# A change to a kernel

A Trainium2 kernel in raw Bass. Each change is traced through the code before it is run; then its result is given, and at the end why.

## The inputs

From the reference program:

~~~python
D_MODEL = 2048
BATCH = 1
SEQ = 256
DEPTH = 1
N_ATTN_HEADS = 8
HEAD_DIM = 128
ATTN_WIDTH = N_ATTN_HEADS * HEAD_DIM
POOL_WIDTH = D_MODEL - ATTN_WIDTH
POOL_WINDOWS = (2, 4, 8, 16)
N_POOL_GROUPS = len(POOL_WINDOWS)
POOL_GROUP_DIM = POOL_WIDTH // N_POOL_GROUPS
MIX_WIDTH = ATTN_WIDTH + POOL_WIDTH
IN_PROJ_WIDTH = 3 * ATTN_WIDTH + POOL_WIDTH
MOBA_BLOCK = 256
MOBA_TOPK = 3
Q_CHUNK = 32
ROT_DIM = HEAD_DIM // 4
ROPE_THETA = 500000.0
D_FF = 5632
EPS = 1e-6
NEG_INF = -1e30
MAX_POS_OFFSET = 1024
kernel_name = "hymba_moba_pool_macaron_layer"
_drawn_inputs = setup_inputs
def setup_inputs(seed: int = 0) -> dict:
    key = jax.random.key(seed)
    ks = jax.random.split(key, 20)
    f32 = jnp.float32
    def normal(k, shape, fan_in):
        return jax.random.normal(k, shape, f32) * (fan_in ** -0.5)
    def gain(k, shape):
        return 1.0 + 0.02 * jax.random.normal(k, shape, f32)
    x = jax.random.normal(ks[0], (BATCH, SEQ, D_MODEL), f32)
    offsets = jax.random.randint(ks[1], (BATCH, 1), 0, MAX_POS_OFFSET, dtype=jnp.int32)
    positions = (jnp.arange(SEQ, dtype=jnp.int32)[None, :] + offsets).astype(jnp.int32)
    return {
        "x": x,
        "positions": positions,
        "norm_ffn1": gain(ks[2], (DEPTH, D_MODEL)),
        "w1_gate": normal(ks[3], (DEPTH, D_MODEL, D_FF), D_MODEL),
        "w1_up": normal(ks[4], (DEPTH, D_MODEL, D_FF), D_MODEL),
        "w1_down": normal(ks[5], (DEPTH, D_FF, D_MODEL), D_FF),
        "norm_mix": gain(ks[6], (DEPTH, D_MODEL)),
        "w_in": normal(ks[7], (DEPTH, D_MODEL, IN_PROJ_WIDTH), D_MODEL),
        "pool_w": normal(ks[8], (DEPTH, N_POOL_GROUPS, POOL_GROUP_DIM, POOL_GROUP_DIM), POOL_GROUP_DIM),
        "pool_scale": 1.0 + 0.1 * jax.random.normal(ks[9], (DEPTH, POOL_WIDTH), f32),
        "w_out": normal(ks[10], (DEPTH, MIX_WIDTH, D_MODEL), MIX_WIDTH),
        "norm_ffn2": gain(ks[11], (DEPTH, D_MODEL)),
        "w2_gate": normal(ks[12], (DEPTH, D_MODEL, D_FF), D_MODEL),
        "w2_up": normal(ks[13], (DEPTH, D_MODEL, D_FF), D_MODEL),
        "w2_down": normal(ks[14], (DEPTH, D_FF, D_MODEL), D_FF),
        "norm_final": gain(ks[15], (D_MODEL,)),
    }
def setup_inputs(seed=0):
    import zlib
    import numpy as np
    out = dict(_drawn_inputs(seed))
    spreads = {}
    factors = {'norm_ffn1': 6.471, 'norm_mix': 5.027, 'norm_ffn2': 8.0, 'norm_final': 2.747}
    for name, (base, spread) in spreads.items():
        noise = np.random.default_rng([zlib.crc32(name.encode()), seed]).standard_normal(out[name].shape)
        drawn = base * np.exp(spread * noise) if base else spread * noise
        out[name] = __import__('jax').numpy.asarray(drawn.astype(out[name].dtype))
    for name, factor in factors.items():
        out[name] = (out[name] * factor).astype(out[name].dtype)
    return out
~~~

## The kernel

This version passes the check below. Parts that the changes do not touch are left out, as marked.

~~~python
from contextlib import ExitStack
import numpy as np
import concourse.bass as bass
from concourse import mybir
F32 = mybir.dt.float32
F32R = mybir.dt.float32r
I32 = mybir.dt.int32
ALU = mybir.AluOpType
ACT = mybir.ActivationFunctionType
AX_X = mybir.AxisListType.X
P = 128
D = 2048
S = 256
FF = 5632
HEADS = 8
HD = 128
AW = HEADS * HD
WINDOWS = (2, 4, 8, 16)
GROUPS = len(WINDOWS)
ROT = HD // 4
THETA = 500000.0
EPS = 1e-6
MASKED = -1e30
SCALE = HD ** -0.5
KT = D // P
FT = FF // P
SB = 4
QCOLS = SB * P
GATE_SBS = FF // QCOLS
PIECE_K = 2
SB_PIECES = KT // PIECE_K
DOWN_PAIRS = KT // 2
DOWN_COLS = 2 * P
DOWN_CHUNKS = [(11 * a + b, n) for a in range(4) for b, n in ((0, 6), (6, 5))]
DOWN_PIECES = [(11 * a + b, n) for a in range(4) for b, n in ((0, 3), (3, 3), (6, 3), (9, 2))]
PAIR_PIECES = len(DOWN_PIECES)
RAW_SLOTS = 4
SPLIT_SLOTS = 4
TURN = 2 * RAW_SLOTS
PIECE = PIECE_K * QCOLS
FFN_TURNS = (2 * GATE_SBS * SB_PIECES + DOWN_PAIRS * PAIR_PIECES) // TURN
GATE_TURNS = 2 * GATE_SBS * SB_PIECES // TURN
MID_TURNS = 12
Q0, K0, Q1, K1, V0, V1, U0, U1, W0 = range(0, 72, 8)
MID_PIECES = MID_TURNS * TURN
HEAD_STEP = 3
SCORES_AT, TURN_AT, VALUES_AT = 36, 39, 43
POOL_HI_AT, POOL_LO_AT = 67, 68
W0_ORDER = (0, 1, 3, 2)
TWO_PI = 2 * np.pi
PI_A = 6.28125
PI_B = float(np.float32(np.round((TWO_PI - PI_A) * 2.0 ** 20) / 2.0 ** 20))
PI_C = float(np.float32(TWO_PI - PI_A - PI_B))
ROUND_MAGIC = 1.5 * 2.0 ** 23
PI_32 = float(np.nextafter(np.float32(np.pi), np.float32(0)))
def layer_kernel(nc, x, positions, norm_ffn1, w1_gate, w1_up, w1_down, norm_mix, w_in, pool_w,
                 pool_scale, w_out, norm_ffn2, w2_gate, w2_up, w2_down, norm_final,
                 c_ident, c_mask, c_ratio, c_freq, out):
    with ExitStack() as ctx:
        place = [(nc.sbuf_base + 31) // 32 * 32]
        def at(name, shape, dt, offset=None):
            size = 4
            for n in shape[1:]:
                size *= n
            if offset is None:
                offset = place[0]
                place[0] += (size + 31) // 32 * 32
            return nc.alloc_sbuf_tensor_at(name, shape, dt, offset=offset)
        xT = at("xT", [P, KT, S], F32)
        act_at = place[0]
        act = at("act", [P, KT, 2 * S], F32R)
        act32 = at("act32", [P, KT, 2 * S], F32, act_at)
        h_at = place[0]
        h = at("h", [P, FT, 2 * S], F32R)
        h32 = at("h32", [P, FT, 2 * S], F32, h_at)
        raw = at("raw", [P, RAW_SLOTS, 2 * PIECE], F32)
        w_hi = at("w_hi", [P, SPLIT_SLOTS, PIECE], F32R)
        w_lo = at("w_lo", [P, SPLIT_SLOTS, PIECE], F32R)
        squares = at("squares", [P, 2 * S], F32)
        square_sum = at("square_sum", [P, 2 * S], F32)
        r_row = at("r_row", [P, S], F32)
        ones = at("ones", [P, P], F32)
        ident = at("ident", [P, P], F32)
        gains = at("gains", [P, 4 * KT + 8], F32)
        r_col = at("r_col", [P, 2], F32)
        col_tmp = at("col_tmp", [P, 2, 2], F32)
        assert place[0] <= nc.sbuf_usable_end
        rows = at("rows", [P, 2, D], F32, h_at)
        end = place[0]
        place[0] = h_at + KT * 2 * S * 4
        qk = at("qk", [P, 2 * HEADS, S], F32)
        v = at("v", [P, 2, AW], F32)
        u = at("u", [P, 2 * GROUPS, S], F32)
        pool_at = place[0]
        window = at("window", [P, 2, 2, S], F32)
        rope_tmp = at("rope_tmp", [ROT, 4, S], F32, pool_at)
        pool_w_sb = at("pool_w_sb", [P, GROUPS, 2, 2 * P], F32)
        mask = at("mask", [P, 2, S], F32)
        cos = at("cos", [ROT, S], F32)
        sin = at("sin", [ROT, S], F32)
        ratio = at("ratio", [P, GROUPS, 16], F32)
        probs_at = place[0]
        probs = at("probs", [P, 2, 2 * S], F32)
        trig = at("trig", [ROT, 4, S], F32, probs_at)
        pos = at("pos", [ROT, S], I32)
        probsT = at("probsT", [P, 2, 3 * P], F32, place[0] - (S * 4))
        place[0] += 3 * P * 2 * 4 - S * 4
        negmax = at("negmax", [P, 2, 2], F32)
        rowsum = at("rowsum", [P, 2, 2], F32)
        rowinv = at("rowinv", [P, 2, 2], F32)
        freq = at("freq", [ROT, 2], F32)
        assert place[0] <= h_at + FT * 2 * S * 4, place[0] - h_at
        place[0] = end
        gain_rows = at("gain_rows", [3 * KT + 8, P], F32, h_at + 16384)
        first_gain_rows = at("first_gain_rows", [KT, P], F32, h_at + 16384 + 4 * P)
        banks = ctx.enter_context(nc.psum_tensor("banks", [P, 8, 512], F32))
        def sem(name):
            return ctx.enter_context(nc.semaphore(name))
        first_const_landed = sem("first_const_landed")
        const_landed = sem("const_landed")
        first_half_landed = sem("first_half_landed")
        x_landed = [sem(f"x_landed{j}") for j in range(4)]
        mixconst_landed = sem("mixconst_landed")
        raw_landed = [sem(f"raw_landed{j}") for j in range(RAW_SLOTS)]
        hi_ready = sem("hi_ready")
        lo_ready = sem("lo_ready")
        piece_used = sem("piece_used")
        ones_ready = sem("ones_ready")
        gains_turned = sem("gains_turned")
        gains_ready = sem("gains_ready")
        x_turned = sem("x_turned")
        x_copied = sem("x_copied")
        quad_read = sem("quad_read")
        x_updated = sem("x_updated")
        act_hi_ready = sem("act_hi_ready")
        act_ready = sem("act_ready")
        half_copied = sem("half_copied")
        gate_scaled = sem("gate_scaled")
        silu_ready = sem("silu_ready")
        up_scaled = sem("up_scaled")
        product_ready = sem("product_ready")
        h_hi_ready = sem("h_hi_ready")
        h_ready = sem("h_ready")
        squares_ready = sem("squares_ready")
        squares_taken = sem("squares_taken")
        sumsq_ready = sem("sumsq_ready")
        meansq_ready = sem("meansq_ready")
        roots_ready = sem("roots_ready")
        newton_step = sem("newton_step")
        r_ready = sem("r_ready")
        trig_step = sem("trig_step")
        sines_ready = sem("sines_ready")
        trig_ready = sem("trig_ready")
        qk_scaled = sem("qk_scaled")
        rope_shuffled = sem("rope_shuffled")
        rope_scaled = sem("rope_scaled")
        qk_ready = sem("qk_ready")
        v_ready = sem("v_ready")
        u_ready = sem("u_ready")
        window_step = sem("window_step")
        pool_step = sem("pool_step")
        pooled_hi_groups = sem("pooled_hi_groups")
        pooled_lo_groups = sem("pooled_lo_groups")
        pool_mixed = sem("pool_mixed")
        pool_mix_hi = sem("pool_mix_hi")
        pool_mix_ready = sem("pool_mix_ready")
        scores_ready = sem("scores_ready")
        scores_masked = sem("scores_masked")
        negmax_ready = sem("negmax_ready")
        exp_ready = sem("exp_ready")
        rowinv_ready = sem("rowinv_ready")
        probs_ready = sem("probs_ready")
        probs_turned = sem("probs_turned")
        probsT_ready = sem("probsT_ready")
        values_ready = sem("values_ready")
        attn_hi_ready = sem("attn_hi_ready")
        attn_ready = sem("attn_ready")
        final_turned = sem("final_turned")
        row_scaled_act = sem("row_scaled_act")
        row_scaled_dve = sem("row_scaled_dve")
        out_stored = sem("out_stored")
        ffns = [
            dict(gate=w1_gate, up=w1_up, down=w1_down, turn=0, sb=0, upd=0, act=0),
            dict(gate=w2_gate, up=w2_up, down=w2_down, turn=FFN_TURNS + MID_TURNS,
                 sb=2 * GATE_SBS + DOWN_PAIRS + 10, upd=DOWN_PAIRS + 4, act=2 * KT),
        ]
        MID_TURN = FFN_TURNS
        MID_SB = 2 * GATE_SBS + DOWN_PAIRS
        MID_UPD = DOWN_PAIRS
        END_TURN = 2 * FFN_TURNS + MID_TURNS
        block = ctx.enter_context(nc.Block())
        @block.sync
        def _(sp):
            def load(dst, src, turn, c, wait=True):
                if wait:
                    sp.wait_ge(lo_ready, turn * TURN + 2 * c - 2 * RAW_SLOTS + 2)
                sp.dma_start(dst, src).then_inc(raw_landed[c % RAW_SLOTS], 16)
            def load_wide(w, kc, col, turn, c, wait=True):
                load(raw[:, c % RAW_SLOTS, :].rearrange("p (t n) -> p t n", n=QCOLS),
                     w[kc * 4 * P:(kc + 1) * 4 * P, bass.ds(col, QCOLS)]
                     .rearrange("(t p) n -> p t n", p=P), turn, c, wait)
            def load_gate_up(f, i, first):
                turn = f["turn"] + 2 * i
                for c in range(8):
                    load_wide(f["gate"] if c < 4 else f["up"], c % 4, i * QCOLS, turn, c,
                              not (first and c < RAW_SLOTS))
            def load_down_two(f, i):
                turn = f["turn"] + GATE_TURNS + 4 * i
                for c in range(16):
                    k, n = DOWN_CHUNKS[c % 8]
                    load(raw[:, c % RAW_SLOTS, 0:n * DOWN_COLS]
                         .rearrange("p (t n) -> p t n", n=DOWN_COLS),
                         f["down"][k * P:(k + n) * P,
                                   bass.ds(i * 2 * DOWN_COLS + (c // 8) * DOWN_COLS, DOWN_COLS)]
                         .rearrange("(t p) n -> p t n", p=P), turn, c)
            def load_start():
                def x_chunk(j):
                    sp.dma_start(rows[:, :, j * 512:(j + 1) * 512],
                                 x[:, j * 512:(j + 1) * 512].rearrange("(t p) n -> p t n", p=P))\
                      .then_inc(x_landed[j], 16)
                def first_half(half, done):
                    sp.dma_start(raw[:, 0, half * PIECE:(half + 1) * PIECE]
                                 .rearrange("p (t n) -> p t n", n=QCOLS),
                                 w1_gate[2 * half * P:2 * (half + 1) * P, 0:QCOLS]
                                 .rearrange("(t p) n -> p t n", p=P)).then_inc(done, 16)
# ... lines 226 to 261 left out
        def _(pe):
            def multiply(turn, p, bank, tiles, k_first, width, operand, last_tile):
                s = p % SPLIT_SLOTS
                pe.wait_ge(lo_ready, turn * TURN + p + 1)
                for b in range(width // P):
                    cols = [slice(j * width + b * P, j * width + (b + 1) * P)
                            for j in range(len(tiles))]
                    for j, k in enumerate(tiles):
                        pe.matmul(banks[:, bank + b, :], w_hi[:, s, cols[j]], operand[:, k, :],
                                  start=k == k_first, stop=k == last_tile, skip_group_check=True)
                    for j, k in enumerate(tiles):
                        mm = pe.matmul(banks[:, bank + b, 0:S], w_lo[:, s, cols[j]],
                                       operand[:, k, 0:S], start=False, stop=k == last_tile,
                                       skip_group_check=True)
                mm.then_inc(piece_used, 1)
            def multiply_sb(turn, p, quad, operand=None, act_from=None):
                n = p % SB_PIECES
                if act_from is not None:
                    pe.wait_ge(act_ready, act_from + PIECE_K * (n + 1))
                multiply(turn, p, 4 * quad, (PIECE_K * n, PIECE_K * n + 1), 0, QCOLS,
                         act if operand is None else operand, KT - 1)
            def sum_squares(norm, cols):
                pe.wait_ge(squares_taken, 8 * (norm + 1))
                pe.wait_ge(ones_ready, 1)
                b = SUM_BANK[norm]
                if norm < 3:
                    for half in range(2):
                        mm = pe.matmul(banks[:, b, 0:S], ones[:, :],
                                       square_sum[:, half * S:(half + 1) * S],
                                       start=half == 0, stop=half == 1)
                if cols:
                    for t in range(2):
                        for half in range(2):
# ... lines 295 to 298 left out
            def turn_x(j):
                pe.wait_ge(x_landed[j], 16)
                for pair in (2 * j, 2 * j + 1):
                    if pair >= 4:
                        pe.wait_ge(x_copied, pair - 3)
                    for i in range(2):
                        for t in range(2):
                            mm = pe.transpose(banks[:, 4 + pair % 4, i * S + t * P:i * S + (t + 1) * P],
                                              rows[:, t, (2 * pair + i) * P:(2 * pair + i + 1) * P],
                                              ident[:, :])
                    mm.then_inc(x_turned, 1)
            def gate_up(f, i, first):
                turn, m = f["turn"] + 2 * i, f["sb"] + 2 * i
                if f["turn"] or not first:
                    pe.wait_ge(quad_read, m - 1)
                for p in range(8):
                    if first and f["turn"] == 0 and p in (2, 4):
                        turn_x(p // 2 + 1)
                    multiply_sb(turn, p, 0, act_from=f["act"] if first else None)
                if f["turn"] or not first:
                    pe.wait_ge(quad_read, m)
                else:
                    pe.wait_ge(x_copied, 8)
                for p in range(8, 16):
                    multiply_sb(turn, p, 1)
                    if first and p == 11:
                        pe.wait_ge(quad_read, m + 1)
                        sum_squares(0 if f["turn"] == 0 else 2, False)
                        if f["turn"] == 0:
                            pe.wait_ge(const_landed, 16 * 4)
                            pe.transpose(banks[:, 1, 0:3 * KT + 8], gain_rows[:, :],
                                         ident[0:3 * KT + 8, 0:3 * KT + 8]).then_inc(gains_turned, 1)
                if first:
                    pe.wait_ge(meansq_ready, 1 if f["turn"] == 0 else 3)
                    if f["turn"] == 0:
                        pe.wait_ge(gains_ready, 2)
            def down_two(f, i):
                turn, m = f["turn"] + GATE_TURNS + 4 * i, f["sb"] + 2 * GATE_SBS + 2 * i
                hs = 0 if f["turn"] == 0 else GATE_SBS
                for p in range(2 * PAIR_PIECES):
                    quad = p // PAIR_PIECES
                    if p % PAIR_PIECES == 0:
                        pe.wait_ge(quad_read, m + quad - 1)
                    k, n = DOWN_PIECES[p % PAIR_PIECES]
                    if quad == 0:
                        pe.wait_ge(h_ready, hs + (k + n - 1) // SB + 1)
                    multiply(turn, p, 4 * quad, range(k, k + n), 0, DOWN_COLS, h, FT - 1)
            def multiply_rows(p, vb):
                n, s = p % SB_PIECES, p % SPLIT_SLOTS
# ... lines 348 to 353 left out
                        w = slice(j * QCOLS, (j + 1) * QCOLS)
                        pe.matmul(bank, act[:, k, hi], w_hi[:, s, w], start=k == 0, stop=False)
                        pe.matmul(bank, act[:, k, lo], w_hi[:, s, w], start=False, stop=False)
                        mm = pe.matmul(bank, act[:, k, hi], w_lo[:, s, w], start=False,
                                       stop=k == KT - 1)
                mm.then_inc(piece_used, 1)
            def head_scores(hd):
                if hd == 0:
                    pe.wait_ge(quad_read, MID_SB + 4)
                pe.wait_ge(qk_ready, 2 if hd < 4 else 4)
                if hd >= 2:
                    pe.wait_ge(scores_masked, hd - 1)
                for t in range(2):
                    mm = pe.matmul(banks[:, 4 + hd % 2, t * S:(t + 1) * S],
                                   qk[:, hd, t * P:(t + 1) * P], qk[:, HEADS + hd, :],
                                   start=True, stop=True)
                mm.then_inc(scores_ready, 1)
            def head_turn(hd):
                pe.wait_ge(probs_ready, hd + 1)
                if hd >= 1:
                    pe.wait_ge(probsT_ready, hd)
                for j, (q, k) in enumerate(((0, 0), (1, 0), (1, 1))):
                    mm = pe.transpose(banks[:, 6, j * P:(j + 1) * P],
                                      probs[:, hd % 2, q * S + k * P:q * S + (k + 1) * P],
                                      ident[:, :])
                mm.then_inc(probs_turned, 1)
            def head_values(hd):
                pe.wait_ge(probsT_ready, hd + 1)
                pe.wait_ge(v_ready, 2 if hd < 4 else 4)
                if hd >= 1:
                    pe.wait_ge(attn_ready, hd)
                d = slice(hd * HD, (hd + 1) * HD)
                pe.matmul(banks[:, 7, 0:S], v[:, 0, d], probsT[:, hd % 2, 0:S],
                          start=True, stop=False, skip_group_check=True)
                pe.matmul(banks[:, 7, P:S], v[:, 1, d], probsT[:, hd % 2, S:S + P],
                          start=False, stop=True, skip_group_check=True).then_inc(values_ready, 1)
            def mix_groups(gs, done, n):
                pe.wait_ge(done, n)
                pe.wait_ge(attn_ready, HEADS)
                if gs[0] == 0:
                    pe.wait_ge(pool_mix_ready, 4)
                for g in gs:
                    for db in range(2):
                        for c in range(2):
                            mm = pe.matmul(banks[:, 4 + 2 * (g % 2) + db, 0:S],
                                           pool_w_sb[:, g, c, db * P:(db + 1) * P],
                                           u[:, 2 * g + c, :], start=c == 0, stop=c == 1)
                        mm.then_inc(pool_mixed, 1)
            def middle():
                for p in range(MID_PIECES):
                    if p < V0:
                        if p % 8 == 0:
                            pe.wait_ge(quad_read, MID_SB - 1 + p // 8)
                        if p == Q1:
                            pe.wait_ge(meansq_ready, 2)
                        multiply_sb(MID_TURN, p, (p // 8) % 2, act_from=KT if p < 8 else None)
                        if p == K0 + 3:
                            pe.wait_ge(quad_read, MID_SB + 1)
                            sum_squares(1, True)
                    elif p < U0:
                        if p == V0:
                            pe.wait_ge(quad_read, MID_SB + 3)
                        multiply_rows(p, (p - V0) // 8)
                    elif p < W0:
                        if p == U0:
                            pe.wait_ge(v_ready, 4)
                        if p == U1:
                            pe.wait_ge(quad_read, MID_SB + 5)
                        multiply_sb(MID_TURN, p, 0)
                    else:
                        sb, n = (p - W0) // 8, p % 8
                        if n == 0:
                            pe.wait_ge(quad_read, MID_SB + 6 if sb == 0 else MID_SB + 5 + sb)
                        k = 4 * W0_ORDER[n // 2] + PIECE_K * (n % 2)
                        if sb == 0:
                            if k < 8:
                                pe.wait_ge(attn_ready, k + 2)
                            else:
                                pe.wait_ge(pool_mix_ready, (k - 12 if k >= 12 else k - 4) + 2)
                        multiply(MID_TURN, p, 4 * (sb % 2), (k, k + 1), 0, QCOLS, h, 11)
                    if (p - SCORES_AT) % HEAD_STEP == 0 and 0 <= (p - SCORES_AT) // HEAD_STEP < HEADS:
                        head_scores((p - SCORES_AT) // HEAD_STEP)
                    if (p - TURN_AT) % HEAD_STEP == 0 and 0 <= (p - TURN_AT) // HEAD_STEP < HEADS:
                        head_turn((p - TURN_AT) // HEAD_STEP)
                    if (p - VALUES_AT) % HEAD_STEP == 0 and 0 <= (p - VALUES_AT) // HEAD_STEP < HEADS:
                        head_values((p - VALUES_AT) // HEAD_STEP)
                    if p == POOL_HI_AT:
                        mix_groups((2, 3), pooled_hi_groups, 2)
                    if p == POOL_LO_AT:
                        mix_groups((0, 1), pooled_lo_groups, 2)
            pe.wait_ge(first_const_landed, 16 * 2)
            pe.transpose(banks[:, 7, 0:KT], first_gain_rows[:, :],
                         ident[0:KT, 0:KT]).then_inc(gains_turned, 1)
            turn_x(0)
            pe.wait_ge(gains_ready, 1)
            turn_x(1)
            for f in ffns:
                gate_up(f, 0, True)
                with pe.Fori(1, GATE_SBS) as i:
                    gate_up(f, i, False)
                with pe.Fori(0, DOWN_PAIRS // 2) as i:
                    down_two(f, i)
                if f["turn"] == 0:
                    middle()
            pe.wait_ge(quad_read, ffns[1]["sb"] + 2 * GATE_SBS + DOWN_PAIRS)
            sum_squares(3, True)
            for j in range(4):
                pe.wait_ge(act_hi_ready, 3 * KT + 4 * j + 4)
                if j == 0:
                    pe.wait_ge(meansq_ready, 4)
                for t in range(2):
                    for k in range(4):
                        mm = pe.transpose(banks[:, 4 * t + j, k * P:(k + 1) * P],
                                          act32[:, 4 * j + k, t * P:(t + 1) * P], ident[:, :])
                mm.then_inc(final_turned, 1)
        @block.scalar
        def _(act_e):
            def round_piece(turn, p, n, width, fresh=False):
                s = p % SPLIT_SLOTS
                if fresh and p == 0:
                    act_e.wait_ge(first_half_landed, 16)
                elif p % 2 == 0 or (fresh and p == 1):
                    act_e.wait_ge(raw_landed[(p // 2) % RAW_SLOTS], (turn + p // TURN + 1) * 16)
                if not (fresh and p < SPLIT_SLOTS):
                    act_e.wait_ge(piece_used, turn * TURN + p - SPLIT_SLOTS + 1)
                off, n = piece_span(p, n, width)
                act_e.activation(w_hi[:, s, 0:n], raw[:, (p // 2) % RAW_SLOTS, off:off + n],
                                 ACT.Copy).then_inc(hi_ready, 1)
            def copy_half(quad, tiles, dst, count):
                act_e.wait_ge(piece_used, count)
                act_e.activation(dst, banks[:, 4 * quad:4 * quad + tiles, S:2 * S],
                                 ACT.Copy).then_inc(half_copied, 1)
            def feed(norm, k, n, upd):
                act_e.wait_ge(x_updated, upd)
                for j in range(n):
                    if norm < 3:
                        act_e.activation(act[:, bass.ds(k + j, 1), 0:S], xT[:, bass.ds(k + j, 1), :],
                                         ACT.Copy, scale=gains[:, bass.ds(k + norm * KT + j, 1)])\
                             .then_inc(act_hi_ready, 1)
                    else:
                        act_e.activation(act32[:, bass.ds(k + j, 1), 0:S], xT[:, bass.ds(k + j, 1), :],
                                         ACT.Copy, scale=gains[:, bass.ds(k + norm * KT + j, 1)])\
                             .then_inc(act_hi_ready, 1)
            def square(k, done=None):
                if done is not None:
                    act_e.wait_ge(squares_taken, done)
                act_e.activation(squares[:, :].rearrange("p (a q) -> p a q", a=2),
                                 xT[:, bass.ds(k, 2), :], ACT.Square).then_inc(squares_ready, 1)
            def square_roots(norm):
                act_e.wait_ge(meansq_ready, norm + 1)
                if norm in COL_NORMS:
                    ins = act_e.activation(col_tmp[:, 0, :], r_col[:, :], ACT.Sqrt)
                if norm in ROW_NORMS:
                    ins = act_e.activation(squares[:, 0:S], r_row[:, :], ACT.Sqrt)
                ins.then_inc(roots_ready, 1)
            def gate_up(f, i, first):
                turn, m = f["turn"] + 2 * i, f["sb"] + 2 * i
                fi = (0 if f["turn"] == 0 else GATE_SBS) + i
                fresh = first and f["turn"] == 0
                for p in range(16):
                    if p == 14 and not first:
                        act_e.wait_ge(gate_scaled, fi + 1)
                    round_piece(turn, p, PIECE_K, QCOLS, fresh)
                    if fresh and p < 8:
                        if p == 0:
                            act_e.wait_ge(gains_ready, 1)
                        act_e.wait_ge(x_copied, p + 1)
                        for k in (2 * p, 2 * p + 1):
                            act_e.activation(act[:, k, 0:S], xT[:, k, :], ACT.Copy,
                                             scale=gains[:, k:k + 1]).then_inc(act_hi_ready, 1)
                    if fresh and p in (3, 5, 7, 9):
                        j = (p - 3) // 2
                        act_e.wait_ge(x_copied, 2 * j + 2)
                        square(4 * j, 2 * j if j else None)
                        square(4 * j + 2, 2 * j + 1)
                    if first and f["turn"] and p in (3, 5):
                        w_update(3, p)
                    if not first and p == 3:
                        copy_half(1, SB, h32[:, bass.ds(SB * i - SB, SB), S:2 * S], turn * TURN)
                    if not first and p == 5:
                        round_h(SB * i - SB, fi)
                    if p == 11:
                        copy_half(0, SB, h32[:, bass.ds(SB * i, SB), 0:S], (turn + 1) * TURN)
                    if p == 14 and not first:
                        silu(SB * i)
                if first:
                    square_roots(0 if fresh else 2)
                    act_e.wait_ge(gate_scaled, fi + 1)
                    silu(SB * i)
            def silu(k):
                act_e.activation(h32[:, bass.ds(k, SB), 0:S], h32[:, bass.ds(k, SB), 0:S],
                                 ACT.Silu).then_inc(silu_ready, 1)
            def round_h(k, n):
                act_e.wait_ge(product_ready, n)
                act_e.activation(h[:, bass.ds(k, SB), 0:S], h32[:, bass.ds(k, SB), S:2 * S],
                                 ACT.Copy).then_inc(h_hi_ready, 1)
            def pair_update(f, k, pair, count, step):
                norm = 1 if f["turn"] == 0 else 3
                if step == 0:
                    act_e.wait_ge(piece_used, count)
                    quad = 1 if step_quad[0] else 0
                    act_e.activation(act32[:, bass.ds(k, 2), S:2 * S],
# ... lines 556 to 563 left out
            def down_two(f, i, first):
                turn = f["turn"] + GATE_TURNS + 4 * i
                for p in range(2 * PAIR_PIECES):
                    round_piece(turn, p, DOWN_PIECES[p % PAIR_PIECES][1], DOWN_COLS)
                    if first and p == 3:
                        copy_half(1, SB, h32[:, FT - SB:FT, S:2 * S], turn * TURN)
                    if first and p == 5:
                        round_h(FT - SB, (1 if f["turn"] == 0 else 2) * GATE_SBS)
                    if not first and p in (3, 5):
                        step_quad[0] = 1
# ... lines 574 to 577 left out
            def w_update(sb, p):
                k = SB * sb
                if p == 3:
                    act_e.wait_ge(piece_used, MID_TURN * TURN + W0 + 8 * (sb + 1))
                    act_e.activation(act32[:, k:k + SB, S:2 * S],
                                     banks[:, 4 * (sb % 2):4 * (sb % 2) + SB, S:2 * S],
                                     ACT.Copy).then_inc(half_copied, 1)
                else:
                    feed(2, k, SB, MID_UPD + sb + 1)
                    square(k, 16 + 2 * sb)
                    square(k + 2, 16 + 2 * sb + 1)
# ... lines 589 to 668 left out
            for f in ffns:
                gate_up(f, 0, True)
                with act_e.Fori(1, GATE_SBS) as i:
                    gate_up(f, i, False)
                down_two(f, 0, True)
                with act_e.Fori(1, DOWN_PAIRS // 2) as i:
                    down_two(f, i, False)
# ... lines 676 to 687 left out
        def _(dve):
            def split_piece(turn, p, n, width):
                s = p % SPLIT_SLOTS
                dve.wait_ge(hi_ready, turn * TURN + p + 1)
                off, n = piece_span(p, n, width)
                dve.tensor_tensor(w_lo[:, s, 0:n], raw[:, (p // 2) % RAW_SLOTS, off:off + n],
                                  w_hi[:, s, 0:n].bitcast(F32), ALU.subtract)\
                   .then_inc(lo_ready, 1)
            def feed(norm, k, n, count):
                for j in range(n):
                    dve.wait_ge(act_hi_ready, count + j + 1)
                    dve.scalar_tensor_tensor(
                        act[:, bass.ds(k + j, 1), S:2 * S], xT[:, bass.ds(k + j, 1), :],
                        gains[:, bass.ds(k + norm * KT + j, 1)],
                        act[:, bass.ds(k + j, 1), 0:S].bitcast(F32),
                        ALU.mult, ALU.subtract).then_inc(act_ready, 1)
            def mean_square(norm):
                dve.wait_ge(sumsq_ready, norm + 1)
                if norm in COL_NORMS:
                    ins = dve.tensor_scalar(r_col[:, :], banks[:, SUM_BANK[norm], S:S + 2], 1.0 / D, EPS,
                                            ALU.mult, ALU.add)
                if norm in ROW_NORMS:
                    ins = dve.tensor_scalar(r_row[:, :], banks[:, SUM_BANK[norm], 0:S], 1.0 / D, EPS,
                                            ALU.mult, ALU.add)
                ins.then_inc(meansq_ready, 1)
            newton_steps = [0]
            def inverse_root(norm):
                def step(ins):
                    newton_steps[0] += 1
                    ins.then_inc(newton_step, 1)
                    dve.wait_ge(newton_step, newton_steps[0])
# ... lines 719 to 731 left out
            def across(row, n):
                return row.unsqueeze(1).to_broadcast([row.shape[0], n, S])
            def add_half(quad, dst, m, half):
                dve.wait_ge(half_copied, half)
                dve.tensor_tensor(dst, banks[:, 4 * quad:4 * quad + SB, 0:S], dst,
                                  ALU.add).then_inc(quad_read, 1)
                dve.wait_ge(quad_read, m)
            def gate_up(f, i, first):
                turn, m = f["turn"] + 2 * i, f["sb"] + 2 * i
                fi = (0 if f["turn"] == 0 else GATE_SBS) + i
                fresh = first and f["turn"] == 0
                norm = 0 if f["turn"] == 0 else 2
                for p in range(16):
                    if fresh and p < 8:
                        dve.wait_ge(x_turned, p + 1)
                        dve.tensor_copy(xT[:, 2 * p:2 * p + 2, :].rearrange("p k q -> p (k q)"),
                                        banks[:, 4 + p % 4, :]).then_inc(x_copied, 1)
                    split_piece(turn, p, PIECE_K, QCOLS)
                    if fresh and p < 8:
                        feed(0, 2 * p, 2, 2 * p)
                    if first and f["turn"] and p in (3, 6):
                        w_update(3, p)
                    if not first and p == 3:
                        product(i, f, m)
                    if not first and p == 6:
                        split_h(SB * i - SB, fi)
                    if first and p == 14:
                        mean_square(norm)
                        if fresh:
                            dve.wait_ge(gains_turned, 2)
                            dve.tensor_copy(gains[:, KT:4 * KT + 8],
                                            banks[:, 1, 0:3 * KT + 8]).then_inc(gains_ready, 1)
                    if p == 11:
                        add_half(0, h32[:, bass.ds(SB * i, SB), 0:S], m + 1, m + 1)
                    if p == (15 if first else 12):
                        if first:
                            inverse_root(norm)
                        g = h32[:, bass.ds(SB * i, SB), 0:S]
                        dve.tensor_tensor(g, g, across(r_row[:, :], SB),
                                          ALU.mult).then_inc(gate_scaled, 1)
            def product(i, f, m):
                fi = (0 if f["turn"] == 0 else GATE_SBS) + i
                k = SB * i - SB
                up = h32[:, bass.ds(k, SB), S:2 * S]
                add_half(1, up, m, m)
                dve.tensor_tensor(up, up, across(r_row[:, :], SB), ALU.mult).then_inc(up_scaled, 1)
                dve.wait_ge(up_scaled, fi)
                dve.wait_ge(silu_ready, fi)
                dve.tensor_tensor(up, up, h32[:, bass.ds(k, SB), 0:S],
                                  ALU.mult).then_inc(product_ready, 1)
            def split_h(k, n):
                dve.wait_ge(h_hi_ready, n)
                dve.tensor_tensor(h[:, bass.ds(k, SB), S:2 * S], h32[:, bass.ds(k, SB), S:2 * S],
                                  h[:, bass.ds(k, SB), 0:S].bitcast(F32),
                                  ALU.subtract).then_inc(h_ready, 1)
            def update(quad, tiles, k, weight, m):
                dve.wait_ge(half_copied, m)
                xs = xT[:, bass.ds(k, tiles), :]
                dve.scalar_tensor_tensor(xs, banks[:, 4 * quad:4 * quad + tiles, 0:S], weight, xs,
                                         ALU.mult, ALU.add).then_inc(quad_read, 1)
                dve.wait_ge(quad_read, m)
                dve.tensor_tensor(xs, xs, act32[:, bass.ds(k, tiles), S:2 * S],
                                  ALU.add).then_inc(x_updated, 1)
            def pair_update(f, k, pair, quad, step):
                if step == 0:
                    update(quad, 2, k, 0.5, f["sb"] + 2 * GATE_SBS + pair + 1)
                elif f["turn"] == 0:
                    feed(1, k, 2, KT + k)
            def down_two(f, i, first):
                turn = f["turn"] + GATE_TURNS + 4 * i
                for p in range(2 * PAIR_PIECES):
                    split_piece(turn, p, DOWN_PIECES[p % PAIR_PIECES][1], DOWN_COLS)
                    if first and p == 3:
                        product(GATE_SBS, f, f["sb"] + 2 * GATE_SBS)
                    if first and p == 6:
                        split_h(FT - SB, (1 if f["turn"] == 0 else 2) * GATE_SBS)
                    if not first and p in (3, 6):
                        pair_update(f, 4 * i - 2, 2 * i - 1, 1, p == 6)
                    if p in (19, 22):
                        pair_update(f, 4 * i, 2 * i, 0, p == 22)
            def w_update(sb, p):
                if p == 3:
                    update(sb % 2, SB, SB * sb, 1.0, MID_SB + 6 + sb + 1)
                else:
                    feed(2, SB * sb, SB, 2 * KT + SB * sb)
# ... lines 817 to 819 left out
                def step(ins):
                    n[0] += 1
                    ins.then_inc(trig_step, 1)
                    dve.wait_ge(trig_step, n[0])
# ... lines 824 to 865 left out
                def step(ins):
                    n[0] += 1
                    ins.then_inc(window_step, 1)
                    dve.wait_ge(window_step, n[0])
                for g in (1, 0):
                    own = u[:, 2 * g:2 * g + 2, :]
                    cur = own
                    for j in range(g + 1):
                        d = 2 ** j
                        nxt = window[:, j % 2, :, :]
                        dve.tensor_copy(nxt[:, :, 0:d], cur[:, :, 0:d])
                        step(dve.tensor_tensor(nxt[:, :, d:S], cur[:, :, d:S], cur[:, :, 0:S - d],
                                               ALU.add))
                        cur = nxt
                    step(dve.tensor_tensor(cur[:, :, 0:16], cur[:, :, 0:16],
                                           ratio[:, g, :].unsqueeze(1).to_broadcast([P, 2, 16]),
                                           ALU.mult))
                    dve.scalar_tensor_tensor(own, cur, 1.0 / WINDOWS[g], own, ALU.mult,
                                             ALU.subtract).then_inc(pooled_lo_groups, 1)
            def middle():
                for p in range(MID_PIECES):
                    split_piece(MID_TURN, p, PIECE_K, QCOLS)
                    if p == 3:
                        pair_update(ffns[0], KT - 2, DOWN_PAIRS - 1, 1, 0)
                    if p == 6:
                        pair_update(ffns[0], KT - 2, DOWN_PAIRS - 1, 1, 1)
                    if p == 8:
                        angles()
                    if p == 14:
                        mean_square(1)
                    if p == 11:
                        dve.wait_ge(sines_ready, 2)
                        dve.tensor_scalar(sin[:, :], sin[:, :], freq[:, 1:2], None,
                                          ALU.mult).then_inc(trig_ready, 1)
                    if 19 <= p < K1 + 16 and 3 <= p % 8 <= 7:
                        rotate((p - 11) // 8, p % 8 - 3)
                    if p in FIRST_ROTATE:
                        rotate(0, FIRST_ROTATE.index(p))
                    if p in (U1 + 3, W0 + 3):
                        ub = (p - U1) // 8
                        us = u[:, SB - SB * ub:2 * SB - SB * ub, :]
                        add_half(0, us, MID_SB + 5 + ub, MID_SB + 5 + ub)
                        dve.tensor_tensor(us, us, across(r_row[:, :], SB),
                                          ALU.mult).then_inc(u_ready, 1)
                        if ub == 1:
                            dve.wait_ge(u_ready, 2)
                            dve.wait_ge(pooled_hi_groups, 2)
                            near_windows()
                    hd = (p - SCORES_AT - 4) // HEAD_STEP
                    if (p - SCORES_AT - 4) % HEAD_STEP == 0 and 0 <= hd < HEADS:
                        if hd >= 2:
                            dve.wait_ge(probs_turned, hd - 1)
                        dve.wait_ge(scores_ready, hd + 1)
                        dve.scalar_tensor_tensor(
                            probs[:, hd % 2, :], banks[:, 4 + hd % 2, :], SCALE,
                            mask[:, :, :].rearrange("p t k -> p (t k)"),
                            ALU.mult, ALU.add).then_inc(scores_masked, 1)
                        dve.wait_ge(scores_masked, hd + 1)
                        dve.tensor_reduce(negmax[:, hd % 2, :],
                                          probs[:, hd % 2, :].rearrange("p (t k) -> p t k", t=2),
                                          AX_X, ALU.max, negate=True).then_inc(negmax_ready, 1)
                    hd = (p - SCORES_AT - 5) // HEAD_STEP
                    if (p - SCORES_AT - 5) % HEAD_STEP == 0 and 0 <= hd < HEADS:
                        dve.wait_ge(exp_ready, 2 * hd + 2)
                        dve.reciprocal(rowinv[:, hd % 2, :],
                                       rowsum[:, hd % 2, :]).then_inc(rowinv_ready, 1)
                        dve.wait_ge(rowinv_ready, hd + 1)
                        for t in range(2):
                            row = probs[:, hd % 2, t * S:(t + 1) * S]
                            ins = dve.tensor_scalar(row, row, rowinv[:, hd % 2, t:t + 1], None,
                                                    ALU.mult)
                        ins.then_inc(probs_ready, 1)
                    hd = (p - VALUES_AT - 5) // HEAD_STEP
                    if (p - VALUES_AT - 5) % HEAD_STEP == 0 and 0 <= hd < HEADS:
                        dve.wait_ge(attn_hi_ready, hd + 1)
                        dve.tensor_tensor(h[:, hd, S:2 * S], banks[:, 7, 0:S],
                                          h[:, hd, 0:S].bitcast(F32),
                                          ALU.subtract).then_inc(attn_ready, 1)
                    if p in (POOL_HI_AT + 4, POOL_LO_AT + 4):
                        gs = (2, 3) if p == POOL_HI_AT + 4 else (0, 1)
                        for j, g in enumerate(gs):
                            for db in range(2):
                                k = HEADS + 2 * g + db
                                dve.wait_ge(pool_mix_hi, (4 if gs[0] == 0 else 0) + 2 * j + db + 1)
                                dve.scalar_tensor_tensor(
                                    h[:, k, S:2 * S], banks[:, 4 + 2 * (g % 2) + db, 0:S],
                                    gains[:, 4 * KT + 2 * g + db:4 * KT + 2 * g + db + 1],
                                    h[:, k, 0:S].bitcast(F32), ALU.mult,
                                    ALU.subtract).then_inc(pool_mix_ready, 1)
                    if p >= W0 + 8 and p % 8 in (3, 6):
                        w_update((p - W0) // 8 - 1, p % 8)
            dve.memset(ones[:, :], 1.0).then_inc(ones_ready, 1)
            dve.wait_ge(gains_turned, 1)
            dve.tensor_copy(gains[:, 0:KT], banks[:, 7, 0:KT]).then_inc(gains_ready, 1)
            for f in ffns:
                gate_up(f, 0, True)
                with dve.Fori(1, GATE_SBS) as i:
                    gate_up(f, i, False)
                down_two(f, 0, True)
                with dve.Fori(1, DOWN_PAIRS // 2) as i:
                    down_two(f, i, False)
                if f["turn"] == 0:
                    middle()
            pair_update(ffns[1], KT - 2, DOWN_PAIRS - 1, 1, 0)
            mean_square(3)
            inverse_root(3)
            for j in range(4):
                dve.wait_ge(final_turned, j + 1)
                dve.tensor_scalar(rows[:, 1, j * 512:(j + 1) * 512], banks[:, 4 + j, :],
                                  r_col[:, 1:2], None, ALU.mult).then_inc(row_scaled_dve, 1)
        @block.gpsimd
        def _(pool):
            def sum_squares(norm):
                for n in range(8):
                    pool.wait_ge(squares_ready, 8 * norm + n + 1)
                    if n == 0:
                        if norm:
                            pool.wait_ge(sumsq_ready, norm)
                        pool.tensor_copy(square_sum[:, :], squares[:, :]).then_inc(squares_taken, 1)
                    else:
                        pool.wait_ge(squares_taken, 8 * norm + n)
                        pool.tensor_tensor(square_sum[:, :], square_sum[:, :], squares[:, :],
                                           ALU.add).then_inc(squares_taken, 1)
            def far_windows():
                n = [0]
                def step(ins):
                    n[0] += 1
                    ins.then_inc(pool_step, 1)
                    pool.wait_ge(pool_step, n[0])
                for g in (3, 2):
                    own = u[:, 2 * g:2 * g + 2, :]
                    cur = own
                    for j in range(g + 1):
                        d = 2 ** j
                        nxt = window[:, j % 2, :, :]
                        pool.tensor_copy(nxt[:, :, 0:d], cur[:, :, 0:d])
                        step(pool.tensor_tensor(nxt[:, :, d:S], cur[:, :, d:S], cur[:, :, 0:S - d],
                                                ALU.add))
                        cur = nxt
                    step(pool.tensor_tensor(cur[:, :, 0:16], cur[:, :, 0:16],
                                            ratio[:, g, :].unsqueeze(1).to_broadcast([P, 2, 16]),
                                            ALU.mult))
                    step(pool.tensor_scalar(cur, cur, 1.0 / WINDOWS[g], None, ALU.mult))
                    pool.tensor_tensor(own, cur, own, ALU.subtract).then_inc(pooled_hi_groups, 1)
            for norm in range(4):
                sum_squares(norm)
                if norm == 1:
                    pool.wait_ge(qk_ready, 4)
                    pool.wait_ge(u_ready, 1)
                    far_windows()
TRIG_STEPS = 10
ROW_NORMS = (0, 1, 2)
COL_NORMS = (1, 3)
SUM_BANK = (0, 0, 0, 4)
FIRST_ROTATE = (11, 15, 16, 17, 18)
QK_TILES = (0, HEADS, SB, HEADS + SB)
def piece_span(p, n, width):
    first = (n if n * width == PIECE or n == 3 else 3) * width
    return (first if p % 2 else 0), n * width
_INS = ["x", "positions", "norm_ffn1", "w1_gate", "w1_up", "w1_down", "norm_mix", "w_in", "pool_w",
        "pool_scale", "w_out", "norm_ffn2", "w2_gate", "w2_up", "w2_down", "norm_final"]
_DROP_LEAD = {"x", "w1_gate", "w1_up", "w1_down", "w_in", "pool_w", "w_out", "w2_gate", "w2_up",
              "w2_down"}
def shape_constants():
    q = np.arange(P)[:, None]
    k = np.arange(S)[None, :]
    mask = np.concatenate([np.where(k <= q + t * P, 0.0, MASKED) for t in range(2)], axis=1)
    t = np.arange(16)
    ratio = np.concatenate([w / np.minimum(t + 1, w) for w in WINDOWS])
    freq = THETA ** (-np.arange(0, ROT, 2, dtype=np.float64) / ROT)
    sign = np.where(np.arange(ROT) < ROT // 2, -1.0, 1.0)
    f = np.float32
    return {
        "c_ident": np.eye(P, dtype=f),
        "c_mask": mask.astype(f),
        "c_ratio": np.broadcast_to(ratio.astype(f), (P, 16 * GROUPS)).copy(),
        "c_freq": np.stack([np.concatenate([freq, freq]), sign], axis=1).astype(f),
    }
def build(nc, args):
    layer_kernel(nc, **args)
def kernel(**inputs):
    import concourse.bacc as _bacc
# ... lines 1048 to 1053 left out
    for name, a in named.items():
        arrays[f"in_{name}"] = a
        ap = nc.dram_tensor(f"in_{name}", a.shape, _mybir.dt.from_np(a.dtype),
                            kind="ExternalInput").ap()
        args[name] = ap[0] if name in _DROP_LEAD else ap
    o = nc.dram_tensor("out_0", (1, S, D), _mybir.dt.float32, kind="ExternalOutput").ap()
# ... lines 1060 to 1064 left out
~~~

## The check

Each version is built for the chip and then run in the instruction-level simulator with its race detector on. The run must end, and the outputs must be finite and agree with the reference within bounds. A version can fail by a data race, a semaphore race, a deadlock, NaN or inf, wrong values, a read of memory that it has not written, or a refusal by the build. The simulator fills memory that was never written with NaN and refuses most reads of bytes that still belong to an earlier tile.

## Change 1, to the kernel above

~~~diff
--- before.py
+++ after.py
@@ -126,6 +126,7 @@
         lo_ready = sem("lo_ready")
         piece_used = sem("piece_used")
         ones_ready = sem("ones_ready")
+        warm_ready = sem("warm_ready")
         gains_turned = sem("gains_turned")
         gains_ready = sem("gains_ready")
         x_turned = sem("x_turned")
@@ -441,12 +442,19 @@
                         mix_groups((2, 3), pooled_hi_groups, 2)
                     if p == POOL_LO_AT:
                         mix_groups((0, 1), pooled_lo_groups, 2)
+            def warm(count, cols):
+                for _ in range(count):
+                    pe.matmul(banks[0:cols, 3, :], h[:, FT - 1, 0:cols], h[:, FT - 2, :],
+                              start=True, stop=True)
+            pe.wait_ge(warm_ready, 1)
+            warm(7, P)
             pe.wait_ge(first_const_landed, 16 * 2)
             pe.transpose(banks[:, 7, 0:KT], first_gain_rows[:, :],
                          ident[0:KT, 0:KT]).then_inc(gains_turned, 1)
             turn_x(0)
             pe.wait_ge(gains_ready, 1)
             turn_x(1)
+            warm(4, P - 1)
             for f in ffns:
                 gate_up(f, 0, True)
                 with pe.Fori(1, GATE_SBS) as i:
@@ -954,6 +962,7 @@
                                     ALU.subtract).then_inc(pool_mix_ready, 1)
                     if p >= W0 + 8 and p % 8 in (3, 6):
                         w_update((p - W0) // 8 - 1, p % 8)
+            dve.memset(h32[:, FT - 2:FT, :], 1.0).then_inc(warm_ready, 1)
             dve.memset(ones[:, :], 1.0).then_inc(ones_ready, 1)
             dve.wait_ge(gains_turned, 1)
             dve.tensor_copy(gains[:, 0:KT], banks[:, 7, 0:KT]).then_inc(gains_ready, 1)
~~~

### Trace

1. The diff, in order.
   - Hunk 1 adds the semaphore `warm_ready`.
   - Hunk 2 adds `warm(count, cols)` on the PE. It writes `banks[0:cols, 3, :]`, with `h[:, FT-1, 0:cols]` stationary and `h[:, FT-2, :]` moving. It is called as `warm(7, P)` after `wait_ge(warm_ready, 1)`, and as `warm(4, P - 1)` after `turn_x(1)`.
   - Hunk 3 adds a DVE memset of `h32[:, FT-2:FT, :]` to 1.0, which increments `warm_ready`.

2. Who writes the operands? FT = 44, so h tiles 42 and 43 are read. Each tile is 2*S*4 = 2048 bytes per partition, so the tiles cover h_at + 86016 to h_at + 90112. `h32` is placed at `h_at` with the same shape, so the memset covers exactly these bytes. The PE waits on `warm_ready`, whose increment rides on the memset itself.

3. Do other tensors overlap those bytes at the start? `rows` is at h_at, [P,2,2048] F32, 16384 bytes. `gain_rows` is at h_at+16384 with a 512-byte row, and `first_gain_rows` follows, ending at h_at+17408. The start loads into these, `raw` and the constants. The mix tensors begin at h_at + 32768 and sum as follows:
   - qk 16384, v 8192, u 8192: offset 65536.
   - window 4096: 69632. pool_w_sb 4*2*256*4 = 8192: 77824. mask 2048: 79872.
   - cos and sin 1024 each: 81920. ratio 256: 82176.
   - probs 4096: 86272. pos 1024: 87296.
   - probsT starts at 86272, takes 3072 and ends at 89344. negmax, rowsum and rowinv are padded to 32 each: 89440. freq 32: 89472.

   So `probs` reaches 86272, above 86016, and `pos`, `probsT`, the statistics and `freq` lie inside tiles 42–43.

4. Are `pos` and `freq` loaded early? If a start DMA writes them, it would race with the memset. Their loads are in omitted lines (load_start is partly left out). `pool_at`, `mask`, `cos` and the rest alias h, which FFN1 fills as 44 tiles before the middle. Every h tile is written by `copy_half` to `h32[:, SB*i:...]`; the last gate block i = 10 writes tiles 40–43. A position load at start would be overwritten by that, so it must come after FFN1's h use. The name `mixconst_landed` fits that placement.

5. Does the later overwriting of tiles 42–43 race with the warm reads? ACT's `copy_half(0, ...)` for tiles 40–43 waits `piece_used` at (turn+1)*TURN with i = 10. Those increments come from PE matmuls issued after the warm matmuls. MATMULs start and complete in program order, per the Trainium skill's TensorE page, so the reads are finished. The memset is ordered through `warm_ready` to the PE, then to ACT.

6. Are the matmul operands legal? `h` is F32R and the memset writes through an F32 view. The kernel's own `h[:, ..., S:2*S]` writes go through the F32R name. Does the F32 writer matter to the builder? `multiply` receives only rounded F32R writes: for example, `w_hi` and `w_lo` are written under their own names, and the FFN's `h` by `round_h` and `split_h`. `round_h` reads `h32` and writes `h`, which suggests a rounding producer is expected for an F32R matmul. Here 1.0 is exactly representable, so the value is unaffected; whether a producer check exists is not shown, and the Trainium skill does not say.

7. Shapes: the first call has stationary [128,128], moving [128,512], output [128,512], exactly one 2 KiB bank. The second has stationary [128,127], output partitions 0–126. A width of 127 is odd: is it legal for F32R? The moving count of 512 is even, and 127 lies on the stationary column and output partition side. The zero region rounds up to four quadrants, so bits are handled over all 128 partitions. A cold 128-column load versus 127 also only affects weight loading. No printed rule forbids 127.

8. Bank 3 conflicts. Before `gate_up`, bank 7 holds gains and banks 4–7 the x turns, so bank 3 is free. In gate_up(0), quad 0 uses banks 0–3, b = 3 included. `multiply` begins with `start=k == k_first`, k = 0, on bank 3, clearing bits over the whole bank and 128 partitions and overwriting all 512 columns. Same-engine PE writes land in order, so the warm result of 128.0 vanishes. The first other reader of bank 3 is `copy_half(0, ...)` after `piece_used`.

9. `start=True, stop=True` closes each warm group, so the group check finds no open group. Bank 3 is first written here, and nothing pending precedes it.

10. Semaphore and deadlock: `warm_ready` has one increment and one wait. The DVE memset stands first with no wait in front, so `warm(7, P)` is released. `ones_ready` still follows. The new PE work adds no other wait; `x_copied` and `gains_ready` counts are untouched.

11. Weighing: values, ordering and liveness close. The riskiest access is the memset of bytes shared with `pos`, `probsT` and `freq`, closed by FFN1's `copy_half` of tiles 40–43 rewriting the same bytes, so no early load can live there. The remaining doubt is a builder refusal over the F32 memset feeding F32R reads. The forecast is a pass.

Verdict before the run: it passes the check (chance of passing: 70 in 100).

### Result

The version read memory that it had not written, or went out of bounds.

~~~text
RuntimeError: Attempt to read data for sbuf tensor h_52 (id: 9) accessed memory that's potentially conflicting with
  - h32_53 (line 68, 
~~~

## Trying a fix

The message, cut after "(line 68,", says that a read through `h` touched bytes that belong to `h32`. Hunk 3 writes tiles 42 and 43 with `dve.memset(h32[:, FT - 2:FT, :], 1.0)`. `warm(7, P)` waits for `warm_ready` and then reads those same bytes as `h[:, FT - 1, 0:cols]` and `h[:, FT - 2, :]`. Nothing has written them through `h` by then, so the wait orders the bytes without making `h` their writer. The printed kernel keeps to one name: `round_h` and `split_h` write `h` before `multiply` reads it, and `silu` and `product` read what was written as `h32`. The repair must make writer and reader share a name. Reading `h32` in `warm` does so with plain F32 operands, as `head_scores` uses, and needs neither an F32R memset nor a rounding step.

~~~diff
--- before.py
+++ after.py
@@ -445,5 +445,5 @@
             def warm(count, cols):
                 for _ in range(count):
-                    pe.matmul(banks[0:cols, 3, :], h[:, FT - 1, 0:cols], h[:, FT - 2, :],
+                    pe.matmul(banks[0:cols, 3, :], h32[:, FT - 1, 0:cols], h32[:, FT - 2, :],
                               start=True, stop=True)
             pe.wait_ge(warm_ready, 1)
~~~

Both warm calls now read through `h32`, the name that the memset wrote, after the same wait. The output still fills one 2 KiB bank, which the first `multiply` on bank 3 overwrites with its start flag. No count or placement changes. The new risk is an F32 matmul with 512 moving columns, twice the width that the printed F32 matmuls use; the width of 127 has no known restriction in F32. A hidden second fault seems unlikely. Chance of passing: 86 in 100.

The patched version passed the check.

The run confirms that the fault is gone and that F32 matmuls of 512 moving columns pass; the patched version was not run on a chip. The patch only quiets the check: bytes, value, order and bank 3 stay as they were. Both warm-up calls stay, but the change's F32R operands are given up. The lines printed show no second place to mend.

## Why change 1 failed

The simulator counts bytes as belonging to the allocation that wrote them last and refuses most reads through another one, even at the same address. The rule is read from the message, which is cut short, and from the check's text on bytes that still belong to an earlier tile.

Before the change, each read of tiles 42 and 43 printed for the first FFN came after a write under the same name. On a chip the address is the same, the semaphore orders the write before the read, and the first `start` matmul of `gate_up` on bank 3 overwrites the warm-up result, so no harm is expected (not run).

The trace in hindsight. Step 2 stopped short: "the memset covers exactly these bytes" is true, but the step took equal addresses as enough and did not ask under which name they were written. Step 6 came close, noting that "the memset writes through an F32 view", but turned it into a question about a builder's rounding rule for F32R. The verdict in step 11 repeats that doubt and ranks `pos`, `probsT` and `freq` as the risk, which is not where the run stopped.

The printed code showed the pattern beforehand: `split_h` takes the rounded half as `h[:, bass.ds(k, SB), 0:S].bitcast(F32)`, not through `h32`. The byte sums in step 3 recount correctly, and the ordering in steps 5, 8 and 10 holds.

To carry over. When a change writes or reads bytes that two allocations share, check that each read goes through the allocation that last wrote those bytes; a `bitcast` of one name keeps it, a second alias does not.
